# Transformer block with state-space mixer, indexed top-64 attention and gated feed-forward

A Trainium2 kernel in Tile, and a series of changes to it. Each change is traced through the code, then its result is given.

TensorE multiplies activations by streamed weight halves: `mm3` forms three products of high and low parts, and `ws_tile` sums 16 row tiles into one of two `acc` buffers in `ps`, which ScalarE evacuates (in `split`, VectorE reads them too). `next_half()` supplies the halves, loaded by `nc.sync` into `raw` and split into `wh` and `wl`. The state-space, indexer and GLU input work are generators, and `pump()` traces one step of each after a product group, in the loops that call it, at the interval given to `add_bg`. Operand dependencies and slots are tracked automatically, and `tc.issue_after` adds an issue order on one engine. The four PSUM banks of `psb` serve `bu` and `ibanks` until `pb.close()`; then `pso` takes their place.

## The inputs

The reference program's inputs, by name, type and shape:

~~~text
x: float32 [1, 256, 2048]
w_in: float32 [1, 2048, 3664]
ssm_a_re: float32 [1, 64, 64]
ssm_a_im: float32 [1, 64, 64]
ssm_log_dt: float32 [1, 64]
ssm_b_re: float32 [1, 64, 64, 16]
ssm_b_im: float32 [1, 64, 64, 16]
ssm_c_re: float32 [1, 64, 16, 64]
ssm_c_im: float32 [1, 64, 16, 64]
ssm_d: float32 [1, 64, 16]
w_glu: float32 [1, 1024, 1024]
b_glu: float32 [1, 1024]
w_out: float32 [1, 2048, 2048]
ln1_g: float32 [1, 2048]
ln1_b: float32 [1, 2048]
w_up: float32 [1, 2048, 5632]
w_gate: float32 [1, 2048, 5632]
conv_w: float32 [1, 3, 5632]
conv_b: float32 [1, 5632]
w_down: float32 [1, 5632, 2048]
ln2_g: float32 [1, 2048]
ln2_b: float32 [1, 2048]
~~~

## The kernel

This version passes the check below. Parts that the changes do not touch are left out, as marked.

~~~python
import math
from contextlib import ExitStack
import numpy as np
import concourse.bass as bass
import concourse.tile as tile
from concourse import mybir
from concourse._compat import with_exitstack
F32 = mybir.dt.float32
F32R = mybir.dt.float32r
I32 = mybir.dt.int32
AF = mybir.ActivationFunctionType
ALU = mybir.AluOpType
AX = mybir.AxisListType
PSUM = bass.MemoryType.PSUM
P = 128
S = 256
D = 2048
NF = 44
ALPHA = 2.0 ** 0.25
EPS = 1e-5
NEG = -1e30
OUT = -3e38
MAGIC = 1.5 * 2.0 ** 23
N_KEEP = 64
SCALE = 128.0 ** -0.5
WARM = 16
SSM_FROM = 6
LEAD = 5
LAG = 5
PACE = 4
BY_DMA = range(0)
PRM = {}
# ... lines 33 to 37 left out
NPRM = _o
CST = {}
# ... lines 40 to 44 left out
NCST = _o
CST_FIRST = CST["twice"][0]
def _constants():
    c = np.zeros((P, NCST), np.float32)
    def put(name, a):
        o, w = CST[name]
        c[:, o:o + w] = a
# ... lines 52 to 67 left out
def block_kernel(ctx: ExitStack, tc: tile.TileContext, x_t, x_n, prm_d, cst_d, ssm_d, w_u_d, w_in_d, w_kw_d, w_v_d,
                 w_glu_d, w_out_d, w_up_d, w_gate4_d, w_gate_d, w_down_d, ln_d, out_d):
    nc = tc.nc
    V, A, G, T = nc.vector, nc.scalar, nc.gpsimd, nc.tensor
    def pool(name, bufs=1, **kw):
        return tc.tile_pool(name=name, bufs=bufs, **kw)
# ... lines 74 to 97 left out
    def load():
        src = halves[state["next"]]
        raw = wraw.tile([P, 1024], F32, name="raw")
        nc.sync.dma_start(out=raw[:, :src.shape[1]], in_=src)
        n = state["next"]
        raws.append((raw, src.shape[1], special.get(n), src if n in BY_DMA else None))
        state["next"] += 1
    def fetch():
        with tc.high_priority():
# ... lines 107 to 109 left out
            h = own[0]() if own else wh.tile([P, 1024], F32R, name="wh")
            A.activation(h[:, :w], raw[:, :w], AF.Copy)
            l = own[1]() if own else wl.tile([P, 1024], F32R, name="wl")
# ... lines 113 to 117 left out
        ready.append((h, l))
    def next_half():
        while len(ready) < state["ahead"] and state["next"] < len(halves):
            fetch()
        return ready.pop(0)
    background = []
    def add_bg(gen, every):
        background.append([gen, every, 0])
    def pump():
        for job in list(background):
            job[2] += 1
            if job[2] >= job[1]:
                job[2] = 0
                if next(job[0], "end") == "end":
                    background.remove(job)
    def drain(gen=None):
        for job in list(background):
            if gen is None or job[0] is gen:
                for _ in job[0]:
                    pass
                background.remove(job)
    tables = []
    def in_turn(*args, **kw):
        if tables:
            with tc.issue_after(tables[-1]):
                ins = A.activation(*args, **kw)
        else:
            ins = A.activation(*args, **kw)
        tables.append(ins.ins)
    def split(h, l, src):
        A.activation(h, src, AF.Copy)
        V.tensor_sub(l, src, h.bitcast(F32))
    def mm3(out, lh, rh, start, stop):
        T.matmul(out, lhsT=lh[0], rhs=rh[0], start=start, stop=False)
        T.matmul(out, lhsT=lh[1], rhs=rh[0], start=False, stop=False)
        return T.matmul(out, lhsT=lh[0], rhs=rh[1], start=False, stop=stop).ins
    def act_tiles(what):
        return [ahl.tile([P, 4, 2, S], F32R, name=f"{what}{j}", tag=f"hl{j}") for j in range(4)]
    def both_parts(tiles):
        return [(t[:, :, 0, :], t[:, :, 1, :]) for t in tiles]
    def wide_half(out, half, tiles, kh):
        def passes(low):
            for k in range(8):
                r = tiles[(kh * 8 + k) // 4][:, k % 4]
                yield low, half[low][:, k * P:(k + 1) * P], r[:, 0] if low else r
        steps = list(passes(1)) + list(passes(0)) if kh else list(passes(0)) + list(passes(1))
        for i, (low, w, r) in enumerate(steps):
            ins = T.matmul(out[:, 0] if low else out, lhsT=w, rhs=r, start=kh == 0 and i == 0, stop=kh == 1 and i == 15)
        return ins.ins
    def add_parts(t, hi, lo):
        A.activation(t, lo, AF.Copy)
        V.tensor_tensor(t, t, hi, op=ALU.add)
    def kt_of(tiles, kt):
        h, l = tiles[kt // 4]
        return h[:, kt % 4, :], l[:, kt % 4, :]
    prm = const.tile([P, NPRM], F32, name="prm")
    cst = const.tile([P, NCST], F32, name="cst")
# ... lines 175 to 181 left out
    raw_b = st.tile([P, 2, 512], F32, name="raw_b", tag="t3")
    raw_c = proj.tile([P, 2, 512], F32, name="raw_c", tag="kv")
    xraw = [proj.tile([P, 1024], F32, name=f"xraw{j}", tag=("qi0", "qi1", "q0", "q1")[j]) for j in range(4)]
    def load_x(j, c=slice(0, 1024)):
        with tc.high_priority():
            nc.sync.dma_start(out=xraw[j][:, c], in_=x_t[:, j * 1024 + c.start:j * 1024 + c.stop])
            h, l = (t[:, c.start // S:c.stop // S] for t in xt[j])
            split(h, l, xraw[j][:, c].rearrange("p (a b) -> p a b", b=S))
    def load_some(t, src, lo, hi):
        nc.sync.dma_start(out=t[:, lo:hi], in_=src[:, lo:hi])
# ... lines 192 to 194 left out
    def by_pieces(n):
        with tc.high_priority():
            raw, h, l = wraw.tile([P, 1024], F32, name="raw"), wh.tile([P, 1024], F32R, name="wh"), wl.tile([P, 1024], F32R, name="wl")
        ready.append((h, l))
        for c in pieces:
            yield
            with tc.high_priority():
                load_some(raw, halves[n], c.start, c.stop)
                split(h[:, c], l[:, c], raw[:, c])
    first_halves = [by_pieces(n) for n in range(3)]
    for g in first_halves:
        next(g)
    state["next"] = 3
    load_some(prm, prm_d, 0, PRM["d"][0])
    for c in pieces:
        load_x(0, c)
        next(first_halves[0], None)
    for g in first_halves[1:]:
        for _ in pieces:
            next(g, None)
    load_some(prm, prm_d, PRM["d"][0], NPRM)
    for c in pieces:
# ... lines 217 to 223 left out
    def pc(name, i=None):
        o, w = PRM[name]
        return prm[:, o:o + w] if i is None else prm[:, o + i:o + i + 1]
    def cc(name, i=None):
        o, w = CST[name]
        return cst[:, o:o + w] if i is None else cst[:, o + i:o + i + 1]
    ident = cc("ident")
    ps = pre.enter_context(pool("ps", space=PSUM))
    def acc_tile():
        return ps.tile([P, 512], F32, name="acc", bufs=2)
    def misc_tile():
        return ps.tile([P, 512], F32, name="misc", bufs=2)
    pb = ExitStack()
    psb = pb.enter_context(pool("psb", space=PSUM))
    warm = st.tile([P, 1024], mybir.dt.bfloat16, name="warm", tag="ustk")[:, :512]
    V.memset(warm, 1.0)
    wp = misc_tile()
    for _ in range(WARM):
        T.matmul(wp, lhsT=warm[:, :P], rhs=warm, start=True, stop=True)
    last_mm = []
    def ws_tile(evac, m=P):
        acc = acc_tile()[:m, :S]
        for kt in range(16):
            if kt % 8 == 0:
                half = next_half()
            c = (kt % 8) * m
            last_mm[:] = [mm3(acc, (half[0][:, c:c + m], half[1][:, c:c + m]), kt_of(xt, kt), kt == 0, kt == 15)]
            pump()
        with tc.high_priority():
            return evac(acc)
    evacs = []
    def proj_tile(name, t=None):
        if t is None:
            t = proj.tile([P, S], F32, name=name)
        evacs.append(ws_tile(lambda acc: A.activation(t, acc[:, :S], AF.Copy)).ins)
        return t
    def proj_four(name, where=proj):
        t = where.tile([P, 4, S], F32, name=name)
        return [proj_tile(name, t[:, i]) for i in range(4)]
    ut, yt, hs = [], [], {}
    def u_tile(ct, acc):
        t = proj.tile([P, 2, P], F32, name=f"u{ct}")
        A.activation(t.rearrange("p two k -> p k two"), acc.rearrange("p (k two) -> p k two", two=2), AF.Copy)
        ut.append(t)
    bu = psb.tile([P, 2, 2, 512], F32, name="bu")
    accs = [a[:, :S] for a in [acc_tile(), acc_tile()] + [bu[:, i, j] for i in range(2) for j in range(2)]]
    for n in range(12):
        q, pair = divmod(n, 3)
        half = next_half()
        if n == 5:
            load_some(cst, cst_d, 0, CST_FIRST)
# ... lines 275 to 278 left out
        for t in range(2):
            for k in range(4):
                c = slice((4 * t + k) * P, (4 * t + k + 1) * P)
                mm3(accs[2 * pair + t], (half[0][:, c], half[1][:, c]), kt_of(xt, 4 * q + k), q == 0 and k == 0, q == 3 and k == 3)
        if q == 3:
            with tc.high_priority():
                for t in range(2):
                    u_tile(2 * pair + t, accs[2 * pair + t])
    first_loads.close()
    sc = ExitStack()
    ssmc = sc.enter_context(pool("ssmc"))
    bt = ssmc.tile([P, 8, 2, 2, P], F32, name="bt")
    cbd = [ssmc.tile([P, 32, 32], F32, name=f"cbd{i}") for i in range(4)]
    dfull = ssmc.tile([P, 8, 4, 32], F32, name="dfull")
    f2 = ssmc.tile([P, 32], F32, name="f2")
    r2 = ssmc.tile([P, 32], F32, name="r2")
    tab = [ssmc.tile([P, 2, 512], F32, name=n) for n in ("cos0", "sin0")]
    def by_pair(out, a, bi, row):
        for s_ in range(2):
            for ch in range(4):
                i = bi * 8 + ch * 2 + s_
                ins = A.activation(out[:, s_, ch * 128:(ch + 1) * 128], row, AF.Copy, scale=a[:, i:i + 1])
        return ins.ins
    def angles(bi, c, s):
        by_pair(c, f2, bi, cc("iota"))
        V.tensor_scalar(s, c, MAGIC, MAGIC, op0=ALU.add, op1=ALU.subtract)
        V.tensor_tensor(c, c, s, op=ALU.subtract)
        in_turn(s, c, AF.Sin, scale=2.0 * math.pi)
        A.activation(c, c, AF.Abs)
        in_turn(c, c, AF.Sin, scale=-2.0 * math.pi, bias=cc("halfpi"))
        return tables[-1]
    small = [at.tile([P, w // 32, 32], F32, name=f"small{i}", tag=t, bufs=n)
             for t, w, n in (("rel", 512, 2), ("score", S, 2), ("kbdl", 512, 1)) for i in range(n)]
    small = [t[:, i] for t in small for i in range(t.shape[1])]
    def t32(dt=F32):
        t = small.pop(0)
        return t if dt == F32 else t.bitcast(dt)
    def tt(a, b, op, o=None):
        o = t32() if o is None else o
        V.tensor_tensor(o, a, b, op=op)
        return o
    def ts(a, s1, op0, s2=None, op1=None, o=None):
        o = t32() if o is None else o
        if op1 is None:
            V.tensor_scalar(o, a, s1, None, op0=op0)
        else:
            V.tensor_scalar(o, a, s1, s2, op0=op0, op1=op1)
        return o
    def stt(a, s, b, op0, op1, o=None):
        o = t32() if o is None else o
        V.scalar_tensor_tensor(o, a, s, b, op0=op0, op1=op1)
        return o
    def round_of(a, k):
        y = ts(a, k, ALU.mult)
        return ts(y, MAGIC, ALU.add, MAGIC, ALU.subtract, y)
# ... lines 334 to 383 left out
    def bc(a):
        return a.unsqueeze(2).broadcast_to([P, 32, 16])
    work = {}
    for what, u_, v_ in (("b", st.tile([P, 2, 32, 16], F32, name="uvB", tag="t5"), st.tile([P, 2, 32, 16], F32, name="oB", tag="t1a")),
                         ("c", proj.tile([P, 2, 32, 16], F32, name="uvC", tag="q0"), proj.tile([P, 2, 32, 16], F32, name="oC", tag="q1"))):
        work[what] = u_, [v_[:, 0], v_[:, 1]]
    def cmul(what, ra, xa, rb, xb, op, o=None):
        uv, free = work[what]
        V.tensor_tensor(uv[:, 0], xa, bc(ra), op=ALU.mult)
        V.tensor_tensor(uv[:, 1], xb, bc(rb), op=ALU.mult)
        if o is None:
            o = free.pop(0)
        V.tensor_tensor(o, uv[:, 0], uv[:, 1], op=op)
        return o
# ... lines 398 to 400 left out
    def blockdiag(dst, src):
        for g in range(2):
            ins = A.activation(dst[:, :, g * 16:g * 16 + 16], src, AF.Copy, scale=cc("mg", g))
        return ins.ins
    bbd = [st.tile([P, 32, 2, 32], F32, name=f"bbd{i}", tag=("cs", "t12b")[i]) for i in range(2)]
    bA = cmul("b", fr, b_re, fi, b_im, ALU.subtract)
    blockdiag(bbd[0][:, :, 0, :], bA)
    bB = cmul("b", frs, b_im, fis, b_re, ALU.add)
    blockdiag(bbd[1][:, :, 0, :], bB)
    bC = cmul("b", ar, bA, ai, bB, ALU.subtract, b_re)
    blockdiag(bbd[0][:, :, 1, :], bC)
    bD = cmul("b", ar, bB, ai, bA, ALU.add, b_im)
    last_b = blockdiag(bbd[1][:, :, 1, :], bD)
    with tc.issue_after(last_b):
        last_angle = angles(0, *tab)
    for ct in range(8):
        tp = misc_tile()
        for h in range(2):
            for ri in range(2):
                k = (h * 2 + ri) * P
                pr = ct * 4 + h * 2
                T.transpose(tp[:, k:k + P], bbd[ri][:, pr:pr + 2].rearrange("p a b c -> p (a b c)"), ident)
        A.activation(bt[:, ct].rearrange("p a b c -> p (a b c)"), tp, AF.Copy)
    def direct():
        with tc.issue_after(last_wl[0]):
            V.tensor_tensor(cn, c_im, bc(nsg), op=ALU.mult)
            own = [(cbd[0], c_re), (cbd[1], cn), (cbd[2], cmul("c", ar, c_re, ai, cn, ALU.add)),
                   (cbd[3], cmul("c", ar, cn, ai, c_re, ALU.subtract))]
        for dst, src in own:
            with tc.issue_after(last_angle):
                blockdiag(dst, src)
            yield
        dp = misc_tile()
        for ct in range(8):
            for q in range(4):
                o = dp[32 * q:32 * q + 32, ct * 32:ct * 32 + 32]
                pr = ct * 4 + q
                T.matmul(o, lhsT=bbd[0][:, pr, 0, :], rhs=cbd[0][:, pr, :], start=True, stop=False)
                T.matmul(o, lhsT=bbd[1][:, pr, 0, :], rhs=cbd[1][:, pr, :], start=False, stop=True)
            yield
        dm = proj.tile([P, 8, 32], F32, name="dm", tag="kw")
        V.tensor_tensor(dm, cc("m32").unsqueeze(1).broadcast_to([P, 8, 32]),
                        pc("d").unsqueeze(2).broadcast_to([P, 8, 32]), op=ALU.mult)
        V.tensor_tensor(dm, dm, dp[:, :256].rearrange("p (a b) -> p a b", b=32), op=ALU.add)
        for q in range(4):
            A.activation(dfull[:, :, q, :], dm, AF.Copy, scale=cc("mq", q))
    def ssm_in(bi):
        ustk = st.tile([P, 2, 2, P], F32, name="ustk")
        for c in range(2):
            for h in range(2):
                for sd in range(2):
                    q = 2 * h + sd
                    for e in range(2):
                        r = 64 * sd + 32 * e
                        nc.sync.dma_start(out=ustk[r:r + 32, c, h, :], in_=ut[2 * bi + c][32 * q:32 * q + 32, 1 - e, :])
        def t4(name):
            return st.tile([P, 2, 512], F32, name=name)
        if bi == 0:
            c, s = tab
        else:
            cs = st.tile([P, 2, 2, 512], F32, name="cs")
            c, s = cs[:, 0], cs[:, 1]
            angles(bi, c, s)
        dec = t4("dec")
        with tc.issue_after(last_angle):
            by_pair(dec, r2, bi, cc("after0"))
        yield
        bu = psb.tile([P, 2, 2, 512], F32, name="bu")
# ... lines 469 to 481 left out
        else:
            t12 = st.tile([P, 2, 2, 512], F32, name="t12b")
# ... lines 484 to 501 left out
    def ssm_out(bi):
        hv = hs[bi]
        yp = misc_tile().rearrange("p (c e k) -> p c e k", c=2, e=2)
        for c_ in range(2):
            ct = 2 * bi + c_
            dd = st.tile([P, P], F32, name="dd")
            with tc.issue_after(last_angle):
                A.activation(dd, ident, AF.Copy, scale=pc("d", ct))
            for e in (1, 0):
                lead = dd if e else dfull[:, ct].rearrange("p a b -> p (a b)")
                T.matmul(yp[:, c_, e, :], lhsT=lead, rhs=ut[ct][:, e, :], start=True, stop=False)
                yield
                k1 = 1 - e
                for ri in range(2):
                    for q in range(4):
                        k = (c_ * 2 + q // 2) * 128
                        T.matmul(yp[32 * q:32 * q + 32, c_, e, k1:], lhsT=cbd[k1 * 2 + ri][:, ct * 4 + q, :],
                                 rhs=hv[ri][:, q % 2, k:k + 128 - k1], start=False, stop=ri == 1)
                    yield
        for c_ in range(2):
            y = proj.tile([P, S], F32, name=f"y{2 * bi + c_}", tag=f"u{2 * bi + c_}")
            A.activation(y.rearrange("p (k e) -> p e k", e=2), yp[:, c_], AF.Copy)
            yt.append(y)
        yield
    def ssm():
        yield from ssm_in(0)
        yield from direct()
        for bi in range(4):
            for _ in range(PACE):
                yield
            if bi < 3:
                yield from ssm_in(bi + 1)
            for _ in range(PACE):
                yield
            yield from ssm_out(bi)
    ssm_job = ssm()
    for ct in range(6, 8):
        if ct == SSM_FROM:
            add_bg(ssm_job, 1)
        ws_tile(lambda acc: u_tile(ct, acc))
    def index_four(name, low_tag):
        parts = [proj.tile([P, 4, S], F32R, name=name + n, tag=tag) for n, tag in (("h", name), ("l", low_tag))]
        tiles = [(parts[0][:, i], parts[1][:, i]) for i in range(4)]
        for h, l in tiles:
            ws_tile(lambda acc: split(h, l, acc[:, :S]))
        return tiles
    qit = index_four("qi0", "qi0l") + index_four("qi1", "q1")
    kw = proj.tile([P, S], F32, name="kw")[0:80]
    ws_tile(lambda acc: A.activation(kw, acc, AF.Copy), m=80)
    kbd = []
    wi = [proj.tile([P, 16], F32, name=f"wi{b}") for b in range(2)]
    nm = []
    def indexer():
        for e in range(2):
            own = cc("mg")[:, e:e + 1]
            A.activation(kbd[0][:, e], kps[:, :S], AF.Copy, scale=own)
            V.scalar_tensor_tensor(kbd[1][:, e], kps[:, :S], own, kbd[0][:, e].bitcast(F32), op0=ALU.mult, op1=ALU.subtract)
        for b in range(2):
            A.activation(wi[b], kps[:, S + b * 128 + 64:S + b * 128 + 80], AF.Copy, scale=1.0 / 32.0)
        yield
        banks = psb.tile([P, 2, 2, 512], F32, name="ibanks", tag="bu")
        for b in range(2):
            w = 128 * (b + 1)
            score = at.tile([P, S], F32, name="score", bufs=2)
            for g in range(4):
                for hp in (2 * g, 2 * g + 1):
                    bank = banks[:, hp // 2 % 2, hp % 2]
                    out = bank[:, :2 * w].rearrange("p (e s) -> p e s", e=2)
                    (qh, ql), (kh, kl) = (t[:, b * 128:(b + 1) * 128] for t in qit[hp]), (t[:, :, 0:w] for t in kbd)
                    for i, (q, k) in enumerate(((qh, kh), (ql, kh), (qh, kl))):
                        with tc.issue_after(last_mm[0]):
                            T.matmul(out, lhsT=q, rhs=k, start=i == 0, stop=i == 2)
                        if i:
                            yield
                    t = at.tile([P, 512], F32, name="rel", bufs=2)
                    A.activation(t[:, :2 * w], bank[:, :2 * w], AF.Relu)
                    for e in range(2):
                        hd = 2 * hp + e
                        V.scalar_tensor_tensor(score[:, :w], t[:, e * w:(e + 1) * w], wi[b][:, hd:hd + 1],
                                               cc("cm")[:, S - w:] if hd == 0 else score[:, :w], op0=ALU.mult, op1=ALU.add)
            m8 = at.tile([P, 8], F32, name="m8", bufs=2)
            for r in range(N_KEEP // 8):
                V.max(m8, score[:, :w])
                V.match_replace(score[:, :w], m8, score[:, :w], OUT)
            V.tensor_scalar(score[:, :w], score[:, :w], OUT * 0.5, NEG, op0=ALU.is_gt, op1=ALU.mult)
            V.tensor_tensor(score[:, :w], score[:, :w], cc("nd")[:, S - w:], op=ALU.add)
            nm.append(score)
    kv = proj.tile([P, 4, S], F32, name="kv")
    kt_ = [proj_tile("k0", kv[:, 0])]
    kp = acc_tile()
    T.matmul(kp[:, :S], lhsT=cc("twice")[0:64, :], rhs=kw[0:64, :], start=True, stop=True)
    for b in range(2):
        T.transpose(kp[:, S + b * 128:S + b * 128 + 80], kw[:, b * 128:(b + 1) * 128], ident[0:80, 0:80])
    kps = at.tile([P, 512], F32, name="kps", tag="rel", bufs=2)
    with tc.high_priority():
        A.activation(kps[:, :S], kp[:, :S], AF.Copy)
        for b in range(2):
            bs = slice(S + b * 128, S + b * 128 + 80)
            A.activation(kps[:, bs], kp[:, bs], AF.Copy)
    while 3 not in hs:
        next(ssm_job)
    kbd.append(st.tile([P, 2, S], F32R, name="kbdh", tag="ustk"))
    kbd.append(at.tile([P, 2, S], F32R, name="kbdl"))
    index_job = indexer()
    add_bg(index_job, 4)
    kt_ += [proj_tile("k1", kv[:, 1])]
    vt = [kv[:, 2 + b] for b in range(2)]
    accs = [acc_tile() for _ in range(2)]
    for n in range(4):
        half = next_half()
        for kt, b in [(kt, b) for kt in range(4) for b in range(2)] if 0 < n < 3 else [(kt, b) for b in range(2) for kt in range(4)]:
            c = kt * S
            xh, xl = kt_of(xt, 4 * n + kt)
            tk = slice(b * 128, (b + 1) * 128)
            last_mm[:] = [mm3(accs[b][:, :S], (xh[:, tk], xl[:, tk]), (half[0][:, c:c + S], half[1][:, c:c + S]),
                              4 * n + kt == 0, 4 * n + kt == 15)]
            pump()
            if 4 * n + kt == 15:
                with tc.high_priority():
                    A.activation(vt[b], accs[b][:, :S], AF.Copy)
    qt = proj_four("q0")
    drain(ssm_job)
    sc.close()
    post = pre.enter_context(pool("post"))
    class Attend:
        def __init__(self, c, b):
            self.c, self.b, self.w = c, b, 128 * (b + 1)
        def scores(self):
            c, b, w = self.c, self.b, self.w
            self.e4 = e4 = post.tile([P, 4, w], F32, name=f"e4{b}", bufs=2)
            self.mx = mx = post.tile([P, 4], F32, name="mx", bufs=4)
            nh = 512 // w
            for g0 in range(0, 4, nh):
                lp = misc_tile()
                for g in range(g0, g0 + nh):
                    T.matmul(lp[:, (g - g0) * w:(g - g0 + 1) * w], lhsT=qt[4 * c + g][:, b * 128:(b + 1) * 128],
                             rhs=kt_[c][:, 0:w], start=True, stop=True)
                for g in range(g0, g0 + nh):
                    hd = c * 4 + g
                    V.scalar_tensor_tensor(e4[:, g], lp[:, (g - g0) * w:(g - g0 + 1) * w], SCALE * 2.0 ** (hd + 1),
                                           nm[b][:, :w], op0=ALU.mult, op1=ALU.add)
            V.tensor_reduce(mx, e4, axis=AX.X, op=ALU.max)
            V.tensor_tensor(mx, mx, cc("nslope")[:, c * 4:c * 4 + 4], op=ALU.mult)
        def weights(self):
            e4 = self.e4
            sm = post.tile([P, 4], F32, name="sm", bufs=2)
            for g in range(4):
                in_turn(e4[:, g], e4[:, g], AF.Exp, scale=2.0 ** -(self.c * 4 + g + 1), bias=self.mx[:, g:g + 1],
                        accum_out=sm[:, g:g + 1])
            rs = post.tile([P, 4], F32, name="rs", bufs=2)
            V.reciprocal(rs, sm)
            for g in range(4):
                V.tensor_scalar(e4[:, g], e4[:, g], rs[:, g:g + 1], None, op0=ALU.mult)
        def turn(self):
            self.pt = []
            for sb in range(self.b + 1):
                tp = misc_tile()
                for g in range(4):
                    T.transpose(tp[:, g * 128:(g + 1) * 128], self.e4[:, g, sb * 128:(sb + 1) * 128], ident)
                t = post.tile([P, 512], F32, name="pt", bufs=3)
                A.activation(t, tp, AF.Copy)
                self.pt.append(t)
        def values(self):
            c, b = self.c, self.b
            op = misc_tile()
            for sb in range(b + 1):
                T.matmul(op, lhsT=vt[sb][:, c * 128:(c + 1) * 128], rhs=self.pt[sb], start=sb == 0, stop=sb == b)
            tk = slice(b * 128, (b + 1) * 128)
            h, l = mix[2 + c]
            split(h[:, :, tk], l[:, :, tk], op.rearrange("p (a b) -> p a b", a=4))
    a00, a10, a01, a11 = (Attend(c, b) for b in range(2) for c in range(2))
    yh4 = [st.tile([P, 4, S], F32R, name=f"yh{i}", tag=("t1a", "t2a")[i]) for i in range(2)]
    yl4 = [st.tile([P, 4, S], F32R, name=f"yl{i}", tag=("t3", "t5")[i]) for i in range(2)]
    yh, yl = ([t[i // 4][:, i % 4] for i in range(8)] for t in (yh4, yl4))
    mix = [None, None, (post.tile([P, 4, S], F32R, name="mixh"), post.tile([P, 4, S], F32R, name="mixl")), None]
    def glu_in():
        for i in range(8):
            with tc.issue_after(evacs[-1]):
                in_turn(yt[i], yt[i], AF.Gelu)
            split(yh[i], yl[i], yt[i])
            yield
    glu_job = glu_in()
    add_bg(glu_job, 1)
    qt += proj_four("q1", post)
    drain(glu_job)
    hl_tiles = act_tiles("mix")
    hl = both_parts(hl_tiles)
    mix = [hl[0], hl[1], mix[2], hl[3]]
    def glu_products(acc, half, kts):
        for kt in kts:
            last_mm[:] = [mm3(acc[:, :S], (half[0][:, kt * P:(kt + 1) * P], half[1][:, kt * P:(kt + 1) * P]), (yh[kt], yl[kt]),
                              kt == 0, kt == 7)]
            pump()
    for nt in range(8):
        h, l = mix[nt // 4]
        acc = acc_tile()
        glu_products(acc, next_half(), range(8))
        sgm = post.tile([P, S], F32, name="sgm", bufs=2)
        in_turn(sgm, acc[:, :S], AF.Sigmoid, bias=pc("bglu", nt))
        V.tensor_tensor(sgm, sgm, yt[nt], op=ALU.mult)
        split(h[:, nt % 4, :], l[:, nt % 4, :], sgm)
        if nt == 3:
            a00.scores()
        if nt == 4:
            a10.scores()
    drain()
    pb.close()
    pso = pre.enter_context(pool("pso", space=PSUM))
    tmp.close()
    zp = ctx.enter_context(pool("zp", side="right"))
    z = zp.tile([P, 2, D], F32, name="z")
    nc.sync.dma_start(out=z, in_=x_n)
    def root_ready(pl):
        t = pl.tile([P, 1], F32, name="root")
        in_turn(t, cc("eps"), AF.Sqrt)
    def mean_of(pl, stats_b):
        mv = pl.tile([P, 2], F32, name="mv", bufs=2)
        V.bn_aggr(mv, stats_b)
        ve = pl.tile([P, 1], F32, name="ve", bufs=2)
        V.tensor_scalar(ve, mv[:, 1:2], EPS, None, op0=ALU.add)
        return mv[:, 0:1], ve
    def root_of(pl, ve):
        sq = pl.tile([P, 1], F32, name="sq", bufs=2)
        in_turn(sq, ve, AF.Sqrt)
        return sq
    def rstd_steps(pl, ve, sq):
        y = pl.tile([P, 1], F32, name="yr", bufs=2)
        V.reciprocal(y, sq)
        yield y
        q = pl.tile([P, 1], F32, name="qr", bufs=2)
        V.scalar_tensor_tensor(q, y, ve, y, op0=ALU.mult, op1=ALU.mult)
        yield y
        V.tensor_scalar(q, q, -0.5, 1.5, op0=ALU.mult, op1=ALU.add)
        yield y
        V.tensor_tensor(y, y, q, op=ALU.mult)
        yield y
    def rstd_of(pl, ve, sq):
        return list(rstd_steps(pl, ve, sq))[-1]
    more = ExitStack()
    wxh = more.enter_context(pool("wxh", 5))
    wxl = more.enter_context(pool("wxl", 4))
    stats = post.tile([P, 2, 4, 6], F32, name="stats")
    def residual(b, db, acc):
        zs = z[:, b, db * 512:(db + 1) * 512]
        V.scalar_tensor_tensor(zs, zs, ALPHA, acc, op0=ALU.mult, op1=ALU.add)
        V.bn_stats(stats[:, b, db, :], zs)
    class Norm1:
        def __init__(self, b):
            self.b, self.tp = b, {}
        def cols(self, j):
            return z[:, self.b, j * 512:(j + 1) * 512]
        def factors(self):
            self.mean, self.ve = mean_of(post, stats[:, self.b])
        def centre(self):
            zs = self.cols(0)
            V.scalar_tensor_tensor(zs, zs, self.mean, ln10[:, 0], op0=ALU.subtract, op1=ALU.mult)
        def root(self):
            self.sq = root_of(post, self.ve)
        def scale(self, js):
            for j in js:
                zs = self.cols(j)
                if j == 0:
                    self.rstd = rstd_of(post, self.ve, self.sq)
                    V.scalar_tensor_tensor(zs, zs, self.rstd, ln10[:, 1], op0=ALU.mult, op1=ALU.add)
                else:
                    V.tensor_scalar(zs, zs, self.mean, self.rstd, op0=ALU.subtract, op1=ALU.mult)
        def turn(self, j):
            self.tp[j] = misc_tile()
            for k in range(4):
                T.transpose(self.tp[j][:, k * 128:(k + 1) * 128], self.cols(j)[:, k * 128:(k + 1) * 128], ident)
        def parts(self, j):
            src = self.tp.pop(j).rearrange("p (a b) -> p a b", a=4)
            if j:
                t = post.tile([P, 4, 128], F32, name="h1f", tag="pt", bufs=3)
                for k in range(4):
                    A.activation(t[:, k], src[:, k], AF.Identity, scale=pc("g1", 4 * j + k), bias=pc("b1", 4 * j + k))
                src = t
            tk = slice(self.b * 128, (self.b + 1) * 128)
            h, l = hl[j]
            split(h[:, :, tk], l[:, :, tk], src)
    def spare(i):
        if i % 11 == 4:
            return lambda: wxh.tile([P, 1024], F32R, name="wxh"), lambda: proj.tile([P, 1024], F32R, name="wxl4", tag="qi0l")
        if i % 11 < 4:
            return lambda: wxh.tile([P, 1024], F32R, name="wxh"), lambda: wxl.tile([P, 1024], F32R, name="wxl")
        n = i % 11 - 5
        return (lambda: proj.tile([P, 1024], F32R, name="wqh", tag=("qi0", "q0")[n]),
                lambda: proj.tile([P, 1024], F32R, name="wql", tag=("qi1", "q1")[n]))
    first = halves_before_spare
    for i in range(22):
        if i % 11 < 7:
            special[first + i] = spare(i)
    def rows_half(out, tiles, kt0, half, b, n):
        tk = slice(b * 128, (b + 1) * 128)
        for k in range(2):
            kt = kt0 + k
            h, l = kt_of(tiles, kt)
            w = slice(k * 512, (k + 1) * 512)
            mm3(out, (h[:, tk], l[:, tk]), (half[0][:, w], half[1][:, w]), kt == 0, kt == n - 1)
            pump()
    def row_banks(i):
        return [pso.tile([P, 512], F32, name=f"o{i}{b}") for b in range(2)]
    oacc = [row_banks(0), row_banks(1), [acc_tile() for _ in range(2)], None]
    a00.weights()
    a10.weights()
# ... lines 807 to 809 left out
    with tc.manual_schedule(engines={mybir.EngineType.PE}):
        for some in (range(4), range(4, 6), range(6, 8)):
            if 6 in some:
                root_ready(post)
                ln10 = proj.tile([P, 2, 512], F32, name="ln10", tag="kv")
                for i in range(2):
                    nc.sync.dma_start(out=ln10[:, i], in_=ln_d[i:i + 1, :512].broadcast_to([P, 512]))
                state["ahead"] = 10
            for db in range(3):
                for i in some:
                    half = next_half()
                    for b in range(2):
                        beside.get(unit, lambda: None)()
                        rows_half(oacc[db][b], mix, 2 * i, half, b, 16)
                        unit += 1
                if 7 in some:
                    for b in range(2):
                        residual(b, db, oacc[db][b])
    oacc[3], gacc = row_banks(1), row_banks(0)
    kept = {}
    def step(s, b):
        if b == 0:
            kept[s] = next_half()
        half = kept[s] if b == 0 else kept.pop(s)
        if s < 8:
            rows_half(oacc[3][b], mix, 2 * s, half, b, 16)
        else:
            rows_half(gacc[b], hl, 2 * (s - 8), half, b, 16)
# ... lines 838 to 891 left out
    gate4 = [at.tile([P, 512], F32, name="gate4", tag="rel", bufs=2) for _ in range(2)]
# ... lines 893 to 901 left out
    act = ff.tile([P, NF, S], F32, name="act")
    ln_t = {}
    def load_ln(which):
        for i, n in enumerate(("g", "b")):
            ln_t[n] = lnp.tile([P, D], F32, name=f"ln{n}")
            nc.sync.dma_start(out=ln_t[n], in_=ln_d[which * 2 + i:which * 2 + i + 1, :].broadcast_to([P, D]))
    with pool("pd", space=PSUM) as pd:
        for f in range(NF):
            pu = []
            for which in range(1 if f < 4 else 2):
                p = pd.tile([P, 2, S], F32, name=f"pd{which}", bufs=2)
                for kh in range(2):
                    last = wide_half(p, next_half(), h1t, kh)
                t = ff.tile([P, S], F32, name=f"sum{which}", bufs=2)
                add_parts(t, p[:, 0], p[:, 1])
                pu.append(t)
            if f < 4:
                if f % 2 == 0:
                    gt = pe0.tile([P, 2, S], F32, name="gt", tag=f"e0{f // 2}")
# ... lines 921 to 924 left out
            hc = ff.tile([P, S], F32, name="hc", bufs=2)
# ... lines 926 to 942 left out
    accs = [[pool_.tile([P, 512], F32, name=f"e{b}{db}") for db in range(4)] for b, pool_ in enumerate((pe0, pe1))]
    def spare2(i):
        if i < 2:
            room = []
            def high():
                room.append(ahl.tile([P, 2, 1024], F32R, name="wx", tag=f"hl{i + 2}"))
                return room[0][:, 0]
            return high, lambda: room.pop()[:, 1]
        return lambda: wx2.tile([P, 1024], F32R, name=f"wxh{i}"), lambda: wx2.tile([P, 1024], F32R, name=f"wxl{i}")
# ... lines 952 to 955 left out
    def act_split(f):
        if f < 1:
            h, l = (ff.tile([P, S], F32R, name=f"act{n}{f}") for n in "hl")
        else:
            slot, place = (f - 1) // 4, (f - 1) % 4
            if place == 0:
                parts[slot] = ahl.tile([P, 4, 2, S], F32R, name="acthl", tag=f"hl{slot % 2}")
            h, l = (parts[slot][:, place, i] for i in range(2))
        split(h, l, act[:, f, :])
        return h, l
    def down(f, b, db, hl, half):
        tk = slice(b * 128, (b + 1) * 128)
        w = slice((db % 2) * 512, (db % 2) * 512 + 512)
        mm3(accs[b][db], (hl[0][:, tk], hl[1][:, tk]), (half[0][:, w], half[1][:, w]), f == 0,
            f == (NF - 1 if (b, db) != (1, 3) else NF - LAG - 1))
    stats = ff.tile([P, 2, 8, 6], F32, name="stats2")
    root_ready(ff)
    def residual2(b, db, whole=True):
        zs = z[:, b, db * 512:(db + 1) * 512]
        V.scalar_tensor_tensor(zs, zs, ALPHA, accs[b][db], op0=ALU.mult, op1=ALU.add)
        for i in range(2 if whole else 0):
            V.bn_stats(stats[:, b, 2 * db + i, :], zs[:, i * 256:i * 256 + 256])
# ... lines 978 to 981 left out
        def cols(db):
            cs = slice(db * 512, (db + 1) * 512)
            return cs, z[:, b, cs]
# ... lines 985 to 997 left out
    def ln2_last(b):
# ... lines 999 to 1004 left out
        def first(c0, w):
            cs = slice(c0, c0 + w)
            V.scalar_tensor_tensor(z[:, b, cs], z[:, b, cs], mean, ln_t["g"][:, cs], op0=ALU.subtract, op1=ALU.mult)
        def store(cs):
            nc.sync.dma_start(out=out_d[b * 128:(b + 1) * 128, cs], in_=z[:, b, cs])
# ... lines 1010 to 1012 left out
        diag = ff.tile([P, P], F32, name="diag")
# ... lines 1014 to 1066 left out
    def ktiles(w):
        k, n = w.shape
        return c(w.reshape(k // P, P, n).transpose(1, 0, 2).reshape(P, -1))
    def pairs(a):
        return a.reshape(32, 2, 64, -1).transpose(1, 2, 0, 3).reshape(P, -1)
    prm = np.zeros((P, NPRM), np.float32)
    def put(name, a):
        o, w = PRM[name]
        prm[:, o:o + w] = a
# ... lines 1076 to 1096 left out
    def ftiles(w):
        return c(w.reshape(16, P, NF, P).transpose(2, 1, 0, 3).reshape(NF, P, 2048))
# ... lines 1099 to 1105 left out
def kernel(**inputs):
# ... lines 1107 to 1110 left out
    for name, a in _layout(inputs).items():
        arrays[f"in_{name}_dram"] = a
        args.append(nc.dram_tensor(f"in_{name}_dram", a.shape, mybir.dt.from_np(a.dtype), kind="ExternalInput").ap())
    args.append(nc.dram_tensor("out_0_dram", (S, D), F32, kind="ExternalOutput").ap())
# ... lines 1115 to 1119 left out
~~~

## The check

Each version is built for the chip and then run in the instruction-level simulator with its race detector on. The run must end, and the outputs must be finite and agree with the reference within bounds. A version can fail by a data race (a PSUM bank conflict among them), a semaphore race, a deadlock, NaN or inf, wrong values, a read of memory that it has not written, or a refusal by the build. The simulator fills memory that was never written with NaN and refuses most reads of bytes that still belong to an earlier tile. Tile gives a tile its slot at its first write; tiles of one tag take their slots in the order in which the code first writes them, while other ready work may be reordered; a deadlock over slots is found when the kernel is built.

## Change 1, to the kernel above

~~~diff
--- before.py
+++ after.py
@@ -257,8 +257,8 @@
             t = proj.tile([P, S], F32, name=name)
         evacs.append(ws_tile(lambda acc: A.activation(t, acc[:, :S], AF.Copy)).ins)
         return t
-    def proj_four(name, where=proj):
-        t = where.tile([P, 4, S], F32, name=name)
+    def proj_four(name):
+        t = proj.tile([P, 4, S], F32, name=name)
         return [proj_tile(name, t[:, i]) for i in range(4)]
     ut, yt, hs = [], [], {}
     def u_tile(ct, acc):
@@ -422,7 +422,7 @@
                 T.transpose(tp[:, k:k + P], bbd[ri][:, pr:pr + 2].rearrange("p a b c -> p (a b c)"), ident)
         A.activation(bt[:, ct].rearrange("p a b c -> p (a b c)"), tp, AF.Copy)
     def direct():
-        with tc.issue_after(last_wl[0]):
+        if 1:
             V.tensor_tensor(cn, c_im, bc(nsg), op=ALU.mult)
             own = [(cbd[0], c_re), (cbd[1], cn), (cbd[2], cmul("c", ar, c_re, ai, cn, ALU.add)),
                    (cbd[3], cmul("c", ar, cn, ai, c_re, ALU.subtract))]
@@ -564,6 +564,7 @@
             w = 128 * (b + 1)
             score = at.tile([P, S], F32, name="score", bufs=2)
             for g in range(4):
+                rel = []
                 for hp in (2 * g, 2 * g + 1):
                     bank = banks[:, hp // 2 % 2, hp % 2]
                     out = bank[:, :2 * w].rearrange("p (e s) -> p e s", e=2)
@@ -575,10 +576,13 @@
                             yield
                     t = at.tile([P, 512], F32, name="rel", bufs=2)
                     A.activation(t[:, :2 * w], bank[:, :2 * w], AF.Relu)
+                    rel.append(t)
+                for hp in (2 * g, 2 * g + 1):
                     for e in range(2):
                         hd = 2 * hp + e
-                        V.scalar_tensor_tensor(score[:, :w], t[:, e * w:(e + 1) * w], wi[b][:, hd:hd + 1],
-                                               cc("cm")[:, S - w:] if hd == 0 else score[:, :w], op0=ALU.mult, op1=ALU.add)
+                        V.scalar_tensor_tensor(score[:, :w], rel[hp % 2][:, e * w:(e + 1) * w],
+                                               wi[b][:, hd:hd + 1], cc("cm")[:, S - w:] if hd == 0 else score[:, :w],
+                                               op0=ALU.mult, op1=ALU.add)
             m8 = at.tile([P, 8], F32, name="m8", bufs=2)
             for r in range(N_KEEP // 8):
                 V.max(m8, score[:, :w])
@@ -603,7 +607,7 @@
     kbd.append(st.tile([P, 2, S], F32R, name="kbdh", tag="ustk"))
     kbd.append(at.tile([P, 2, S], F32R, name="kbdl"))
     index_job = indexer()
-    add_bg(index_job, 4)
+    add_bg(index_job, 5)
     kt_ += [proj_tile("k1", kv[:, 1])]
     vt = [kv[:, 2 + b] for b in range(2)]
     accs = [acc_tile() for _ in range(2)]
@@ -680,22 +684,31 @@
                 in_turn(yt[i], yt[i], AF.Gelu)
             split(yh[i], yl[i], yt[i])
             yield
-    glu_job = glu_in()
-    add_bg(glu_job, 1)
-    qt += proj_four("q1", post)
-    drain(glu_job)
+    add_bg(glu_in(), 1)
+    qt += proj_four("q1")
+    drain()
+    pb.close()
+    pso = pre.enter_context(pool("pso", space=PSUM))
     hl_tiles = act_tiles("mix")
     hl = both_parts(hl_tiles)
     mix = [hl[0], hl[1], mix[2], hl[3]]
     def glu_products(acc, half, kts):
         for kt in kts:
-            last_mm[:] = [mm3(acc[:, :S], (half[0][:, kt * P:(kt + 1) * P], half[1][:, kt * P:(kt + 1) * P]), (yh[kt], yl[kt]),
-                              kt == 0, kt == 7)]
-            pump()
+            mm3(acc[:, :S], (half[0][:, kt * P:(kt + 1) * P], half[1][:, kt * P:(kt + 1) * P]), (yh[kt], yl[kt]),
+                kt == 0, kt == 7)
+    def glu_acc(nt):
+        return pso.tile([P, 512], F32, name="glu", tag=("o00", "o01", "o10", "o11")[nt % 4])
+    first_glu = [(glu_acc(nt), next_half()) for nt in range(2)]
+    for some in (range(6), range(6, 8)):
+        for acc, half in first_glu:
+            glu_products(acc, half, some)
     for nt in range(8):
         h, l = mix[nt // 4]
-        acc = acc_tile()
-        glu_products(acc, next_half(), range(8))
+        if nt < 2:
+            acc = first_glu[nt][0]
+        else:
+            acc = glu_acc(nt)
+            glu_products(acc, next_half(), range(8))
         sgm = post.tile([P, S], F32, name="sgm", bufs=2)
         in_turn(sgm, acc[:, :S], AF.Sigmoid, bias=pc("bglu", nt))
         V.tensor_tensor(sgm, sgm, yt[nt], op=ALU.mult)
@@ -704,9 +717,6 @@
             a00.scores()
         if nt == 4:
             a10.scores()
-    drain()
-    pb.close()
-    pso = pre.enter_context(pool("pso", space=PSUM))
     tmp.close()
     zp = ctx.enter_context(pool("zp", side="right"))
     z = zp.tile([P, 2, D], F32, name="z")
@@ -739,7 +749,7 @@
         return list(rstd_steps(pl, ve, sq))[-1]
     more = ExitStack()
     wxh = more.enter_context(pool("wxh", 5))
-    wxl = more.enter_context(pool("wxl", 4))
+    wxl = more.enter_context(pool("wxl", 5))
     stats = post.tile([P, 2, 4, 6], F32, name="stats")
     def residual(b, db, acc):
         zs = z[:, b, db * 512:(db + 1) * 512]
@@ -780,9 +790,7 @@
             h, l = hl[j]
             split(h[:, :, tk], l[:, :, tk], src)
     def spare(i):
-        if i % 11 == 4:
-            return lambda: wxh.tile([P, 1024], F32R, name="wxh"), lambda: proj.tile([P, 1024], F32R, name="wxl4", tag="qi0l")
-        if i % 11 < 4:
+        if i % 11 < 5:
             return lambda: wxh.tile([P, 1024], F32R, name="wxh"), lambda: wxl.tile([P, 1024], F32R, name="wxl")
         n = i % 11 - 5
         return (lambda: proj.tile([P, 1024], F32R, name="wqh", tag=("qi0", "q0")[n]),
~~~

This change moves `q1` into `proj`, drops the `last_wl[0]` edge in `direct()`, groups `rel` tiles in pairs, steps `index_job` every fifth pump, and runs the GLU in `pso`. Two things are to be checked: whether `q1` can take the slot holding the low part of `qi1` without waiting on matmuls queued behind its own projection, and whether `direct()` is fully ordered by its operands' dependencies.

`index_four("qi1", "q1")` puts the low parts of `qi1` in tag `q1` of `proj`, which has one slot. `indexer()` reads them as `ql`, last at `b` = 1, `hp` = 7. That is step 32: one step to the first `yield`, then two per `hp`, `ql` in the first of the two. With `add_bg(index_job, 5)` it falls on pump 160. `k1`, the V loop and `q0` give 16 + 32 + 64 = 112 pumps, so pump 160 is the 48th of `q1`: `kt` = 15 of its third tile, which `last_mm[0]` then names.

The first evacuation into `q1` needs the slot, so it waits for that read. The read issues after the third tile's last product. The third tile needs an `acc` buffer, and both are held by the first two tiles, whose evacuations write the waiting `q1`. The circle closes.

In `direct()`, `cn`, the `cmul` results and the `blockdiag` copies remain ordered by the tiles they write and read; the removed edge carried no data.

Verdict: it deadlocks.

Result: the version deadlocked.

~~~text
DeadlockException: Deadlock detected!
Tile ln10_3723 (needed by I-3724, InstDMACopy from kernel.py::824) is waiting for a slot of tag 'kv' of pool 'proj' (bufs=1); all of that tag's slots are held by kv_1972.
Tile q1_2590 (needed by I-2682, InstActivation from kernel.py::258) is waiting for a slot of tag 'q1' (without tag= or offset=, a tile's tag is its name) of pool 'proj' (bufs=1); all of that tag's slots are held by qi1l_1449.
Tile acc_2758 (needed by I-2765, InstMatmult from kernel.py::151) is waiting for a slot of tag 'acc' (without tag= or offset=, a tile's tag is its name) of pool 'ps' (bufs=2); all of that tag's slots are held by acc_2591, acc_2683.
[cut]
~~~

## Change 2, to the kernel above

This one passes the check and is taken as given; later changes start from it.

~~~diff
--- before.py
+++ after.py
@@ -247,7 +247,7 @@
             if kt % 8 == 0:
                 half = next_half()
             c = (kt % 8) * m
-            last_mm[:] = [mm3(acc, (half[0][:, c:c + m], half[1][:, c:c + m]), kt_of(xt, kt), kt == 0, kt == 15)]
+            mm3(acc, (half[0][:, c:c + m], half[1][:, c:c + m]), kt_of(xt, kt), kt == 0, kt == 15)
             pump()
         with tc.high_priority():
             return evac(acc)
@@ -257,8 +257,8 @@
             t = proj.tile([P, S], F32, name=name)
         evacs.append(ws_tile(lambda acc: A.activation(t, acc[:, :S], AF.Copy)).ins)
         return t
-    def proj_four(name, where=proj):
-        t = where.tile([P, 4, S], F32, name=name)
+    def proj_four(name):
+        t = proj.tile([P, 4, S], F32, name=name)
         return [proj_tile(name, t[:, i]) for i in range(4)]
     ut, yt, hs = [], [], {}
     def u_tile(ct, acc):
@@ -564,21 +564,25 @@
             w = 128 * (b + 1)
             score = at.tile([P, S], F32, name="score", bufs=2)
             for g in range(4):
+                rel = []
                 for hp in (2 * g, 2 * g + 1):
                     bank = banks[:, hp // 2 % 2, hp % 2]
                     out = bank[:, :2 * w].rearrange("p (e s) -> p e s", e=2)
                     (qh, ql), (kh, kl) = (t[:, b * 128:(b + 1) * 128] for t in qit[hp]), (t[:, :, 0:w] for t in kbd)
-                    for i, (q, k) in enumerate(((qh, kh), (ql, kh), (qh, kl))):
-                        with tc.issue_after(last_mm[0]):
-                            T.matmul(out, lhsT=q, rhs=k, start=i == 0, stop=i == 2)
-                        if i:
-                            yield
+                    T.matmul(out, lhsT=qh, rhs=kh, start=True, stop=False)
+                    T.matmul(out, lhsT=ql, rhs=kh, start=False, stop=False)
+                    yield
+                    T.matmul(out, lhsT=qh, rhs=kl, start=False, stop=True)
+                    yield
                     t = at.tile([P, 512], F32, name="rel", bufs=2)
                     A.activation(t[:, :2 * w], bank[:, :2 * w], AF.Relu)
+                    rel.append(t)
+                for hp in (2 * g, 2 * g + 1):
                     for e in range(2):
                         hd = 2 * hp + e
-                        V.scalar_tensor_tensor(score[:, :w], t[:, e * w:(e + 1) * w], wi[b][:, hd:hd + 1],
-                                               cc("cm")[:, S - w:] if hd == 0 else score[:, :w], op0=ALU.mult, op1=ALU.add)
+                        V.scalar_tensor_tensor(score[:, :w], rel[hp % 2][:, e * w:(e + 1) * w],
+                                               wi[b][:, hd:hd + 1], cc("cm")[:, S - w:] if hd == 0 else score[:, :w],
+                                               op0=ALU.mult, op1=ALU.add)
             m8 = at.tile([P, 8], F32, name="m8", bufs=2)
             for r in range(N_KEEP // 8):
                 V.max(m8, score[:, :w])
@@ -680,10 +684,11 @@
                 in_turn(yt[i], yt[i], AF.Gelu)
             split(yh[i], yl[i], yt[i])
             yield
-    glu_job = glu_in()
-    add_bg(glu_job, 1)
-    qt += proj_four("q1", post)
-    drain(glu_job)
+    add_bg(glu_in(), 1)
+    qt += proj_four("q1")
+    drain()
+    pb.close()
+    pso = pre.enter_context(pool("pso", space=PSUM))
     hl_tiles = act_tiles("mix")
     hl = both_parts(hl_tiles)
     mix = [hl[0], hl[1], mix[2], hl[3]]
~~~

## Change 3, on top of change 2

~~~diff
--- before.py
+++ after.py
@@ -247,7 +247,7 @@
             if kt % 8 == 0:
                 half = next_half()
             c = (kt % 8) * m
-            mm3(acc, (half[0][:, c:c + m], half[1][:, c:c + m]), kt_of(xt, kt), kt == 0, kt == 15)
+            last_mm[:] = [mm3(acc, (half[0][:, c:c + m], half[1][:, c:c + m]), kt_of(xt, kt), kt == 0, kt == 15)]
             pump()
         with tc.high_priority():
             return evac(acc)
@@ -569,11 +569,11 @@
                     bank = banks[:, hp // 2 % 2, hp % 2]
                     out = bank[:, :2 * w].rearrange("p (e s) -> p e s", e=2)
                     (qh, ql), (kh, kl) = (t[:, b * 128:(b + 1) * 128] for t in qit[hp]), (t[:, :, 0:w] for t in kbd)
-                    T.matmul(out, lhsT=qh, rhs=kh, start=True, stop=False)
-                    T.matmul(out, lhsT=ql, rhs=kh, start=False, stop=False)
-                    yield
-                    T.matmul(out, lhsT=qh, rhs=kl, start=False, stop=True)
-                    yield
+                    for i, (q, k) in enumerate(((qh, kh), (ql, kh), (qh, kl))):
+                        with tc.issue_after(last_mm[0]):
+                            T.matmul(out, lhsT=q, rhs=k, start=i == 0, stop=i == 2)
+                        if i:
+                            yield
                     t = at.tile([P, 512], F32, name="rel", bufs=2)
                     A.activation(t[:, :2 * w], bank[:, :2 * w], AF.Relu)
                     rel.append(t)
@@ -602,12 +602,10 @@
         for b in range(2):
             bs = slice(S + b * 128, S + b * 128 + 80)
             A.activation(kps[:, bs], kp[:, bs], AF.Copy)
-    while 3 not in hs:
-        next(ssm_job)
     kbd.append(st.tile([P, 2, S], F32R, name="kbdh", tag="ustk"))
     kbd.append(at.tile([P, 2, S], F32R, name="kbdl"))
     index_job = indexer()
-    add_bg(index_job, 4)
+    add_bg(index_job, 5)
     kt_ += [proj_tile("k1", kv[:, 1])]
     vt = [kv[:, 2 + b] for b in range(2)]
     accs = [acc_tile() for _ in range(2)]
@@ -694,13 +692,21 @@
     mix = [hl[0], hl[1], mix[2], hl[3]]
     def glu_products(acc, half, kts):
         for kt in kts:
-            last_mm[:] = [mm3(acc[:, :S], (half[0][:, kt * P:(kt + 1) * P], half[1][:, kt * P:(kt + 1) * P]), (yh[kt], yl[kt]),
-                              kt == 0, kt == 7)]
-            pump()
+            mm3(acc[:, :S], (half[0][:, kt * P:(kt + 1) * P], half[1][:, kt * P:(kt + 1) * P]), (yh[kt], yl[kt]),
+                kt == 0, kt == 7)
+    def glu_acc(nt):
+        return pso.tile([P, 512], F32, name="glu", tag=("o00", "o01", "o10", "o11")[nt % 4])
+    first_glu = [(glu_acc(nt), next_half()) for nt in range(2)]
+    for some in (range(6), range(6, 8)):
+        for acc, half in first_glu:
+            glu_products(acc, half, some)
     for nt in range(8):
         h, l = mix[nt // 4]
-        acc = acc_tile()
-        glu_products(acc, next_half(), range(8))
+        if nt < 2:
+            acc = first_glu[nt][0]
+        else:
+            acc = glu_acc(nt)
+            glu_products(acc, next_half(), range(8))
         sgm = post.tile([P, S], F32, name="sgm", bufs=2)
         in_turn(sgm, acc[:, :S], AF.Sigmoid, bias=pc("bglu", nt))
         V.tensor_tensor(sgm, sgm, yt[nt], op=ALU.mult)
@@ -709,9 +715,6 @@
             a00.scores()
         if nt == 4:
             a10.scores()
-    drain()
-    pb.close()
-    pso = pre.enter_context(pool("pso", space=PSUM))
     tmp.close()
     zp = ctx.enter_context(pool("zp", side="right"))
     z = zp.tile([P, 2, D], F32, name="z")
@@ -744,7 +747,7 @@
         return list(rstd_steps(pl, ve, sq))[-1]
     more = ExitStack()
     wxh = more.enter_context(pool("wxh", 5))
-    wxl = more.enter_context(pool("wxl", 4))
+    wxl = more.enter_context(pool("wxl", 5))
     stats = post.tile([P, 2, 4, 6], F32, name="stats")
     def residual(b, db, acc):
         zs = z[:, b, db * 512:(db + 1) * 512]
@@ -785,9 +788,7 @@
             h, l = hl[j]
             split(h[:, :, tk], l[:, :, tk], src)
     def spare(i):
-        if i % 11 == 4:
-            return lambda: wxh.tile([P, 1024], F32R, name="wxh"), lambda: proj.tile([P, 1024], F32R, name="wxl4", tag="qi0l")
-        if i % 11 < 4:
+        if i % 11 < 5:
             return lambda: wxh.tile([P, 1024], F32R, name="wxh"), lambda: wxl.tile([P, 1024], F32R, name="wxl")
         n = i % 11 - 5
         return (lambda: proj.tile([P, 1024], F32R, name="wqh", tag=("qi0", "q0")[n]),
~~~

This change queues the indexer's matmuls behind `last_mm[0]`, steps `index_job` every fifth pump, drops the loop advancing `ssm_job`, and runs the GLU in `pso`. Two things are to be checked: whether the last reads of tag `q1` can issue without any projection that needs `q1` evacuated first, and whether `kbdh` and `ibanks` share tags `ustk` and `bu` with `ssm_in` without a cyclic wait.

The low parts of `qi1` hold the single slot of tag `q1`. `indexer()` reads them as `ql`, last for `b` = 1, `hp` = 7 in step 32, since step 1 ends at the first `yield` and each `hp` takes two more. Every fifth pump makes that pump 160. Up to the end of `q0` there are 16 + 32 + 64 = 112 pumps, so 48 fall in `q1`, and the step comes after `kt` = 15 of the third tile. `ws_tile` has just set `last_mm[:]` to that product.

So the last `ql` read issues behind the third tile. That tile's first matmul needs one of two `acc` buffers. The first and second `q1` tiles hold both until evacuated, and both evacuations write `q1`, whose slot stays taken until the `ql` read is done. Each waits for the next.

`kbdh` is first written in step 1 and `ibanks` in step 2, and `indexer()` reads no result of `ssm_job`. Neither `ustk` nor `bu` is a link of the circle at `q1`, so their order cannot open it.

Verdict: it deadlocks.

Result: the version deadlocked.

~~~text
DeadlockException: Deadlock detected!
Tile ln10_3723 (needed by I-3724, InstDMACopy from kernel.py::822) is waiting for a slot of tag 'kv' of pool 'proj' (bufs=1); all of that tag's slots are held by kv_1972.
Tile q1_2590 (needed by I-2682, InstActivation from kernel.py::258) is waiting for a slot of tag 'q1' (without tag= or offset=, a tile's tag is its name) of pool 'proj' (bufs=1); all of that tag's slots are held by qi1l_1449.
Tile acc_2758 (needed by I-2765, InstMatmult from kernel.py::151) is waiting for a slot of tag 'acc' (without tag= or offset=, a tile's tag is its name) of pool 'ps' (bufs=2); all of that tag's slots are held by acc_2591, acc_2683.
[cut]
~~~

## Change 4, on top of change 2

~~~diff
--- before.py
+++ after.py
@@ -247,7 +247,7 @@
             if kt % 8 == 0:
                 half = next_half()
             c = (kt % 8) * m
-            mm3(acc, (half[0][:, c:c + m], half[1][:, c:c + m]), kt_of(xt, kt), kt == 0, kt == 15)
+            last_mm[:] = [mm3(acc, (half[0][:, c:c + m], half[1][:, c:c + m]), kt_of(xt, kt), kt == 0, kt == 15)]
             pump()
         with tc.high_priority():
             return evac(acc)
@@ -257,8 +257,8 @@
             t = proj.tile([P, S], F32, name=name)
         evacs.append(ws_tile(lambda acc: A.activation(t, acc[:, :S], AF.Copy)).ins)
         return t
-    def proj_four(name):
-        t = proj.tile([P, 4, S], F32, name=name)
+    def proj_four(name, where=proj):
+        t = where.tile([P, 4, S], F32, name=name)
         return [proj_tile(name, t[:, i]) for i in range(4)]
     ut, yt, hs = [], [], {}
     def u_tile(ct, acc):
@@ -684,11 +684,10 @@
                 in_turn(yt[i], yt[i], AF.Gelu)
             split(yh[i], yl[i], yt[i])
             yield
-    add_bg(glu_in(), 1)
-    qt += proj_four("q1")
-    drain()
-    pb.close()
-    pso = pre.enter_context(pool("pso", space=PSUM))
+    glu_job = glu_in()
+    add_bg(glu_job, 1)
+    qt += proj_four("q1", post)
+    drain(glu_job)
     hl_tiles = act_tiles("mix")
     hl = both_parts(hl_tiles)
     mix = [hl[0], hl[1], mix[2], hl[3]]
~~~

This change puts `q1` back in `post`, sets `last_mm` in `ws_tile`, drains only `glu_job` after the `q1` projection, and leaves `pso` to open after the GLU. Two things are to be checked: whether `index_job` has filled `nm` before `a00.scores()` and finished with `ibanks` before `pb.close()`, and whether `post` has room for `q1` beside its other tiles.

`indexer()` ends in step 34: one step to its first `yield`, 32 for sixteen `hp` passes, and the last for the closing `Relu` and the second `nm.append(score)`. At `add_bg(index_job, 4)` that is pump 136. `k1`, the V loop and `q0` give 16 + 32 + 64 = 112, so it is the 24th of the 64 pumps in `q1`. Both entries of `nm` and the last reads of `ibanks` are traced before `drain(glu_job)`. `a00.scores()` comes at `nt == 3`, and `pb.close()` after the whole GLU loop, behind a full `drain()`.

`post` opens directly after `sc.close()` has freed `ssmc`: `bt` 16 KiB per partition, four `cbd` 16, `dfull` 4, `tab` 8, so 44 KiB. Of the large tiles printed for `post`, `mixh` and `mixl` take 8 KiB, the `e4` tiles 12, `pt` 6, `sgm` 2 and `q1` 4, together 32 KiB; the statistics are far below 1 KiB. Tag `q1` of `post` has no earlier tile, so its first evacuation waits for no `ql` read.

Verdict: it passes the check.

Result: the version passed the check.
